# A change to a kernel

A Trainium2 kernel in Tile for eight cores. Each change is traced through the code before it is run; then its result is given, and at the end why.

## The inputs

From the reference program:

~~~python
D_MODEL = 1024
BATCH = 1
SEQ = 2048
DEPTH = 1
N_META = 16
EPS = 1e-6
A_HEADS = 4
A_DK = 128
A_DV = 128
A_CONV = 4
A_CHUNK = 64
A_WK = A_HEADS * A_DK
A_WV = A_HEADS * A_DV
B_HEADS = 4
B_DK = 128
B_DV = 128
B_CHUNK = 16
B_WK = B_HEADS * B_DK
B_WV = B_HEADS * B_DV
PROJ_SPLITS = (A_WK, A_WK, A_WV, A_HEADS, A_HEADS, A_WV, B_WK, B_WK, B_WV, B_WV, D_MODEL, D_MODEL)
PROJ_WIDTH = sum(PROJ_SPLITS)
kernel_name = 'hybrid_gdn_hgrn2_gated_merge'
_first_inputs = setup_float32
_narrow_inputs = setup_float32
~~~

The reference program's inputs, by name, type and shape, before any split over the cores:

~~~text
x: bfloat16 [1, 2048, 1024]
meta_tokens: bfloat16 [16, 1024]
norm_w: bfloat16 [1, 1024]
w_in: bfloat16 [1, 1024, 6152]
conv_w: bfloat16 [1, 4, 1536]
a_log: bfloat16 [1, 4]
dt_bias: bfloat16 [1, 4]
gnorm_a: bfloat16 [1, 128]
gnorm_b: bfloat16 [1, 128]
hgrn_lower_bounds: bfloat16 [1, 512]
w_branch_a: bfloat16 [1, 512, 1024]
w_branch_b: bfloat16 [1, 512, 1024]
w_out: bfloat16 [1, 1024, 1024]
final_norm_w: bfloat16 [1024]
~~~

## The kernel

This version passes the check below.

~~~python
import numpy as np
import ml_dtypes
from concourse import mybir
import concourse.bass as bass
BF = mybir.dt.bfloat16
F32 = mybir.dt.float32
U16 = mybir.dt.uint16
ACT = mybir.ActivationFunctionType
OP = mybir.AluOpType
GROUPS = [list(range(8))]
def input_shard_spec():
    return {}
def _tables():
    p = np.arange(128)
    r, c = p[:, None], p[None, :]
    blk = (r // 32 == c // 32) & (r % 32 < 16) & (c % 32 < 16)
    sel = np.zeros((128, 4))
    for h in range(4):
        sel[32 * h : 32 * h + 16, h] = 1
    cols = [r == c, r <= c, r > c, (r <= c) & blk, (r > c) & blk, np.ones((128, 128)), sel]
    um, lm = [], []
    for s in (2, 4, 8, 16, 32, 64, 128):
        m = (r // s == c // s) & (r % s < s // 2) & (c % s >= s // 2)
        um.append(m)
        lm.append(m.T)
    cat = lambda l: np.concatenate([np.asarray(x, np.float32) for x in l], axis=1).astype(ml_dtypes.bfloat16)
    selm = np.zeros((8, 35, 152), np.float32)
    for q in range(8):
        for m in range(16):
            selm[q, m, 132 + m] = 1
            for h in range(4):
                selm[q, m, 32 * h + m] = 1
        for j in range(3):
            selm[q, 13 + j if q == 0 else 32 + j, 149 + j] = 1
    return cat(cols), cat(um + lm), selm.astype(ml_dtypes.bfloat16)
def kernel(tc, ins, outs):
    nc = tc.nc
    V, S, G, T, SY = nc.vector, nc.scalar, nc.gpsimd, nc.tensor, nc.sync
    cbf, msk, selm = _tables()
    cbf_d = nc.inline_tensor(cbf, name="ctab")
    msk_d = nc.inline_tensor(msk, name="mtab")
    selm_d = nc.inline_tensor(selm, name="selm")
    x_d = ins["x"][0]
    out_d = outs[0][0]
    def bc(ap, shape):
        return ap.to_broadcast(shape)
    with (
        tc.sbuf_pool(name="per", bufs=1) as per,
        tc.sbuf_pool(name="wp", bufs=8) as wp,
        tc.sbuf_pool(name="tp", bufs=2) as tp,
        tc.psum_pool(name="pp", bufs=3) as pp,
        tc.psum_pool(name="sp", bufs=4) as sp,
        tc.psum_pool(name="mp", bufs=1) as mp,
    ):
        cnt = [0, "ld"]
        def stage(n):
            cnt[1] = n
        NB = {"h2": 3, "f4": 2, "h1": 3, "f2": 4, "tmp4": 2, "sf": 2, "st": 2, "lf": 2}
        def T_(shape, dt=BF, pool=per, tag=None):
            cnt[0] += 1
            n = f"{cnt[1]}_{cnt[0]}"
            if tag in NB:
                return pool.tile(shape, dt, name=n, tag=tag, bufs=NB[tag])
            if tag:
                return pool.tile(shape, dt, name=n, tag=tag)
            return pool.tile(shape, dt, name=n)
        def big():
            return T_([128, 512], F32, sp, "sc")
        ph = {"set": None, "bar": None, "cur": []}
        NOSYNC = mybir.DependencyInfo(mybir.DependencyClass.NoSync, mybir.DependencyReason.DATA)
        LE, SG, SI = "natural_log_exp_and_others", "sigmoid_and_others", "silu_and_others"
        def act(st, *args, **kw):
            if ph["set"] != st:
                bar = S.preload_act_table_set(st)
                for i in ph["cur"]:
                    tc.add_manual_dep(bar.ins, i.ins.name, NOSYNC, reason="table set")
                ph.update(set=st, bar=bar, cur=[])
            i = S.activation(*args, **kw)
            tc.add_manual_dep(i.ins, ph["bar"].ins.name, NOSYNC, reason="table set")
            ph["cur"].append(i)
            return i
        WU = T_([128, 512], BF, per, "A3")
        G.memset(WU[:], 1.0)
        pw = T_([128, 512], F32, mp, "mp")
        for i in range(14):
            T.matmul(pw[:], lhsT=WU[:, 0:128], rhs=WU[:], start=True, stop=True)
        AUX = T_([35, 1024], BF, per, "A8")
        V.memset(AUX[:], 0.0)
        X = T_([128, 2, 1024])
        pid = nc.sync.partition_id()
        SY.dma_start(out=X[:], in_=x_d[bass.ds(pid * 256, 256), :].rearrange("(a p) d -> p a d", p=128))
        SY.dma_start(out=AUX[32:35, :], in_=x_d[bass.ds(((pid + 7) & 7) * 256 + 253, 3), :])
        SELM = T_([35, 152])
        SY.dma_start(out=SELM[:], in_=selm_d[bass.ds(pid, 1), :, :].rearrange("o r c -> (o r) c"))
        C = T_([128, cbf.shape[1]])
        S.dma_start(out=C[:], in_=cbf_d[:, :])
        SV = T_([58, 128])
        S.dma_start(out=SV[48:56, :], in_=ins["norm_w"][0].rearrange("(j p) -> j p", p=128))
        S.dma_start(out=AUX[0:16, :], in_=ins["meta_tokens"][:, :])
        G.dma_start(out=SV[0:48, :], in_=ins["conv_w"][0].rearrange("t (j p) -> (t j) p", p=128))
        G.dma_start(out=SV[56:57, :], in_=ins["gnorm_a"][:, :])
        G.dma_start(out=SV[57:58, :], in_=ins["gnorm_b"][:, :])
        WAB = T_([128, 8, 8])
        wv = ins["w_in"][0].rearrange("(k p) c -> p k c", p=128)
        G.dma_start(out=WAB[:], in_=wv[:, :, 1536:1544])
        ALDT = T_([128, 2, 4])
        G.dma_start(out=ALDT[:, 0, :], in_=ins["a_log"][0].partition_broadcast(128))
        G.dma_start(out=ALDT[:, 1, :], in_=ins["dt_bias"][0].partition_broadcast(128))
        def wload(c0):
            w = T_([128, 8, 512], BF, wp, "w")
            SY.dma_start(out=w[:], in_=wv[:, :, c0 : c0 + 512])
            return w
        Wk = wload(512)
        Wf = wload(2568)
        MK = T_([128, msk.shape[1]])
        SY.dma_start(out=MK[:], in_=msk_d[:, :])
        Wv = wload(1024)
        Wq = wload(0)
        Wbq = wload(2056)
        Wi = wload(3080)
        Wz = wload(1544)
        Wg = wload(3592)
        Wga = [wload(4104), wload(4616)]
        Wgb = [wload(5128), wload(5640)]
        def bload(name):
            w = T_([128, 4, 1024], BF, wp, "w")
            SY.dma_start(out=w[:], in_=ins[name][0].rearrange("(k p) c -> p k c", p=128))
            return w
        WBA, WBB = bload("w_branch_a"), bload("w_branch_b")
        WO = []
        for n in range(2):
            w = T_([128, 8, 512], BF, wp, "w")
            SY.dma_start(out=w[:], in_=ins["w_out"][0].rearrange("(k p) c -> p k c", p=128)[:, :, 512 * n : 512 * n + 512])
            WO.append(w)
        FNW = T_([128, 1024])
        G.dma_start(out=FNW[:], in_=ins["final_norm_w"][:].partition_broadcast(128))
        IDN, MLE, MGT, MLEB, MGTB, ONES = (C[:, 128 * i : 128 * i + 128] for i in range(6))
        SEL = C[:, 768:772]
        UM = [MK[:, 128 * i : 128 * i + 128] for i in range(7)]
        LM = [MK[:, 896 + 128 * i : 1024 + 128 * i] for i in range(7)]
        CV = T_([128, 4], F32)
        V.memset(CV[:, 0:1], 1e-6)
        V.memset(CV[:, 1:2], 128e-12)
        V.memset(CV[:, 2:3], 128e-6)
        V.memset(CV[:, 3:4], 1.0)
        SELF = T_([128, 4], F32)
        G.tensor_copy(SELF[:], SEL)
        EPS, EPSA, EPSB, ONE1 = (CV[:, i : i + 1] for i in range(4))
        stage("norm")
        SS = T_([128, 3], F32)
        V.memset(SS[:], 0.0)
        junk = T_([128, 1024], BF, tp, "h2")
        act(LE, junk[:], X[:, 0, :], ACT.Square, accum_out=SS[:, 0:1])
        junk2 = T_([128, 1024], BF, tp, "h2")
        V.scalar_tensor_tensor(junk2[:], X[:, 1, :], 1.0, X[:, 1, :], OP.mult, OP.mult, accum_out=SS[:, 1:2])
        junk3 = T_([128, 1024], BF, tp, "h2")
        act(LE, junk3[0:35, :], AUX[:, :], ACT.Square, accum_out=SS[0:35, 2:3])
        RL = T_([128, 3], F32)
        act(LE, RL[:], SS[:], ACT.Ln, bias=EPS, scale=1.0 / 1024)
        RS = T_([128, 3], F32)
        act(LE, RS[:], RL[:], ACT.Exp, scale=-0.5)
        DG = T_([128, 2, 128])
        for a in range(2):
            V.tensor_scalar(DG[:, a, :], IDN, RS[:, a : a + 1], None, OP.mult)
        SELS = T_([35, 152])
        V.tensor_scalar(SELS[:], SELM[:], RS[0:35, 2:3], None, OP.mult)
        pv = T_([128, 1024], BF, sp, "sc")
        T.transpose(pv[:, 0:58], SV[:, :], IDN[0:58, 0:58])
        SVT = T_([128, 58], F32)
        V.tensor_copy(SVT[:], pv[:, 0:58])
        CW = lambda t, j: SVT[:, 12 * t + j : 12 * t + j + 1]
        NW = lambda k: SVT[:, 48 + k : 49 + k]
        GNA, GNB = SVT[:, 56:57], SVT[:, 57:58]
        XA = T_([128, 8, 408], BF, per, "A11")
        for k in range(8):
            pa = T_([128, 512], F32, sp, "sc")
            T.matmul(pa[:, 0:152], lhsT=AUX[:, 128 * k : 128 * k + 128], rhs=SELS[:, :], start=True, stop=True)
            for a in range(2):
                T.matmul(pa[:, 152 + 128 * a : 280 + 128 * a], lhsT=X[:, a, 128 * k : 128 * k + 128], rhs=DG[:, a, :], start=True, stop=True)
            if k % 2:
                S.activation(XA[:, k, :], pa[:, 0:408], ACT.Copy, scale=NW(k))
            else:
                V.tensor_scalar(XA[:, k, :], pa[:, 0:408], NW(k), None, OP.mult)
        XM = XA[:, :, 0:128]
        XT = XA[:, :, 128:408]
        def projT(w, c, off=24):
            n = 280 - off
            ps = T_([128, 512], F32, pp, "pp")
            for k in range(8):
                T.matmul(ps[:, 0:n], lhsT=w[:, k, 128 * c : 128 * c + 128], rhs=XT[:, k, off:280], start=k == 0, stop=k == 7)
            return ps
        stage("ab")
        pab = T_([128, 512], F32, mp, "mp")
        for i in range(3):
            for k in range(8):
                lt = XM[:, k, :] if i == 2 else XT[:, k, 24 + 128 * i : 152 + 128 * i]
                T.matmul(pab[:, 8 * i : 8 * i + 8], lhsT=lt, rhs=WAB[:, k, :], start=k == 0, stop=k == 7)
        pab3 = pab[:, 0:24].rearrange("p (i c) -> p i c", i=3)
        Y = T_([128, 3, 8], F32)
        V.tensor_scalar(Y[:, :, 0:4], pab3[:, :, 0:4], -1.0, None, OP.mult)
        V.tensor_tensor(Y[:, :, 4:8], pab3[:, :, 4:8], bc(ALDT[:, 1, :].unsqueeze(1), [128, 3, 4]), OP.add)
        YA = T_([128, 3, 8], F32)
        V.scalar_tensor_tensor(YA[:], Y[:], -1.0, Y[:], OP.mult, OP.max)
        act(LE, YA[:], YA[:], ACT.Exp, scale=-1.0)
        act(LE, YA[:], YA[:], ACT.Ln, bias=ONE1)
        SPL = T_([128, 3, 8], F32)
        V.scalar_tensor_tensor(SPL[:], Y[:], 0.0, YA[:], OP.max, OP.add)
        EA = T_([128, 4], F32)
        act(LE, EA[:], ALDT[:, 0, :], ACT.Exp)
        BE = T_([128, 3, 4], F32)
        act(LE, BE[:], SPL[:, :, 0:4], ACT.Exp, scale=-1.0)
        GG = T_([128, 3, 4], F32)
        V.scalar_tensor_tensor(GG[:], SPL[:, :, 4:8], -1.0, bc(EA[:].unsqueeze(1), [128, 3, 4]), OP.mult, OP.mult)
        g9 = T_([128, 9], F32)
        b9 = T_([128, 9], F32)
        for dst, src in ((g9, GG), (b9, BE)):
            V.tensor_copy(dst[:, 0:8].rearrange("p (h a) -> p a h", a=2), src[:, 0:2, :])
            tmp = T_([128, 4], F32, tp, "tmp4")
            V.tensor_tensor(tmp[:], src[:, 2, :], SEL, OP.mult)
            V.reduce_sum(dst[:, 8:9], tmp[:], axis=mybir.AxisListType.X)
        ghi = T_([128, 9])
        V.tensor_copy(ghi[:], g9[:])
        glo = T_([128, 9])
        V.tensor_tensor(glo[:], g9[:], ghi[:], OP.subtract)
        GL = T_([128, 2, 9, 128], BF, per, "A2")
        for i, gs in enumerate((ghi, glo)):
            for ch in range(9):
                V.tensor_scalar(GL[:, i, ch, :], MLEB if ch == 8 else MLE, gs[:, ch : ch + 1], None, OP.mult)
        stage("convk")
        SQ = {n: T_([128, 4, 276], BF, per, "SQ" + n) for n in "qkv"}
        DCW = T_([128, 4096], BF, per, "A9")[:].rearrange("p (i h t c) -> p i h t c", i=2, h=4, t=4)
        def conv_pe(n, w, base, i):
            for h in range(4):
                n0 = 20 * i
                ps = projT(w, h, n0)
                pb = T_([128, 280], BF, tp, "pb")
                S.copy(pb[:, n0:280], ps[:, 0 : 280 - n0])
                pc = T_([128, 512], F32, pp, "pp")
                for t in range(4):
                    T.matmul(pc[:, n0:276], lhsT=DCW[:, i, h, t, :], rhs=pb[:, 1 + n0 + t : 277 + t], start=t == 0, stop=t == 3)
                act(SI, SQ[n][:, h, n0:276], pc[:, n0:276], ACT.Silu)
        def conv_proj(n, w, base):
            for h in range(4):
                ps = projT(w, h, 0)
                j = base + h
                acc = T_([128, 512], F32, tp, "f2")[:, 0:276]
                S.activation(acc, ps[:, 4:280], ACT.Copy, scale=CW(3, j))
                for t in (2, 1, 0):
                    V.scalar_tensor_tensor(acc, ps[:, 1 + t : 277 + t], CW(t, j), acc, OP.mult, OP.add)
                act(SI, SQ[n][:, h, :], acc, ACT.Silu)
        conv_proj("k", Wk, 4)
        for i, base in enumerate((8, 0)):
            for h in range(4):
                for t in range(4):
                    G.tensor_scalar(DCW[:, i, h, t, :], IDN, CW(t, base + h), None, OP.mult)
        KM = T_([128, 4, 32])
        V.memset(KM[:], 0.0)
        V.tensor_copy(KM[:, :, 0:16], SQ["k"][:, :, 0:16])
        stage("knorm")
        KR = SQ["k"][:, :, 20:276]
        K2 = T_([128, 4, 256], BF, per, "A3")
        for h in range(4):
            V.tensor_tensor(K2[:, h, :], KR[:, h, :], KR[:, h, :], OP.mult)
        KM2 = T_([128, 128])
        KMf = KM[:].rearrange("p h t -> p (h t)")
        V.tensor_tensor(KM2[:], KMf, KMf, OP.mult)
        pn = T_([128, 512], F32, mp, "mp")
        for ch in range(8):
            h, a = divmod(ch, 2)
            T.matmul(pn[:, ch : ch + 1], lhsT=K2[:, h, 128 * a : 128 * a + 128], rhs=ONES[:, 0:1], start=True, stop=True)
        T.matmul(pn[:, 8:9], lhsT=KM2[:], rhs=ONES[:, 0:1], start=True, stop=True)
        LNK = T_([128, 9], F32)
        act(LE, LNK[:], pn[:, 0:9], ACT.Ln, bias=EPS)
        RN = T_([128, 9], F32)
        act(LE, RN[:], LNK[:], ACT.Exp, scale=-0.5)
        IRN = T_([128, 9], F32)
        act(LE, IRN[:], LNK[:], ACT.Exp, scale=0.5)
        RNB = T_([128, 9], F32)
        V.tensor_tensor(RNB[:], RN[:], b9[:], OP.mult)
        CC = T_([128, 9], F32)
        V.tensor_tensor(CC[:], RNB[:], RN[:], OP.mult)
        CCN = T_([128, 9], F32)
        V.tensor_scalar(CCN[:], CC[:], -1.0, None, OP.mult)
        def KTc(ch):
            if ch == 8:
                return KMf
            h, a = divmod(ch, 2)
            return SQ["k"][:, h, 20 + 128 * a : 148 + 128 * a]
        def QTc(ch):
            h, a = divmod(ch, 2)
            return SQ["q"][:, h, 20 + 128 * a : 148 + 128 * a]
        stage("decay")
        DT = T_([128, 9, 128], BF, per, "A4")
        EGB = T_([128, 8, 128], BF, per, "A5")
        for q in range(3):
            n = 1 if q == 2 else 4
            ps = big()
            for i in range(2):
                T.matmul(ps[:, 0 : 128 * n], lhsT=MGTB if q == 2 else MGT, rhs=GL[:, i, 4 * q : 4 * q + n, :].rearrange("p c i -> p (c i)"), start=i == 0, stop=i == 1)
            act(LE, DT[:, 4 * q : 4 * q + n, :].rearrange("p c i -> p (c i)"), ps[:, 0 : 128 * n], ACT.Exp)
        for q in range(2):
            ps = big()
            for i in range(2):
                T.matmul(ps[:], lhsT=ONES, rhs=GL[:, i, 4 * q : 4 * q + 4, :].rearrange("p c i -> p (c i)"), start=i == 0, stop=i == 1)
            act(LE, EGB[:, 4 * q : 4 * q + 4, :].rearrange("p c i -> p (c i)"), ps[:], ACT.Exp)
        pst = T_([128, 512], F32, mp, "mp")
        for ci, (m, mb) in enumerate(((MLE, MLEB), (MGT, MGTB), (ONES, None))):
            for i, gs in enumerate((ghi, glo)):
                T.matmul(pst[:, 9 * ci : 9 * ci + 8], lhsT=m, rhs=gs[:, 0:8], start=i == 0, stop=i == 1)
            if mb is not None:
                for i, gs in enumerate((ghi, glo)):
                    T.matmul(pst[:, 9 * ci + 8 : 9 * ci + 9], lhsT=mb, rhs=gs[:, 8:9], start=i == 0, stop=i == 1)
        EC = T_([128, 26], F32)
        act(LE, EC[:], pst[:, 0:26], ACT.Exp)
        EGLE, EGGT, EGT = EC[:, 0:9], EC[:, 9:18], EC[:, 18:26]
        DTC = T_([128, 9, 128])
        G.tensor_tensor(DTC[:], DT[:], bc(MLE.unsqueeze(1), [128, 9, 128]), OP.mult)
        KGT = T_([128, 9], F32)
        V.tensor_tensor(KGT[:], RN[:], EGGT, OP.mult)
        stage("Bf")
        FS = T_([128, 4, 276], F32, per, "A6")
        KA = T_([128, 4, 276])
        for h in range(4):
            ps = projT(Wf, h, 0)
            act(SG, FS[:, h, :], ps[:, 4:280], ACT.Sigmoid)
            act(SG, KA[:, h, :], ps[:, 4:280], ACT.Sigmoid, scale=-1.0)
        stage("Bq")
        QB = T_([128, 4, 256])
        for h in range(4):
            ps = projT(Wbq, h)
            act(SI, QB[:, h, :], ps[:, 0:256], ACT.Silu)
        stage("U")
        U = T_([128, 9, 128])
        L = T_([128, 9, 128])
        X0 = T_([128, 9, 128])
        X1 = T_([128, 9, 128])
        for t in (X0, X1):
            G.tensor_copy(t[:], bc(IDN.unsqueeze(1), [128, 9, 128]))
        NG = [4, 4, 1]
        for q in range(3):
            n = NG[q]
            ps = big()
            for i in range(n):
                ch = 4 * q + i
                T.matmul(ps[:, 128 * i : 128 * i + 128], lhsT=KTc(ch), rhs=KTc(ch), start=True, stop=True)
                V.scalar_tensor_tensor(U[:, ch, :], ps[:, 128 * i : 128 * i + 128], CCN[:, ch : ch + 1], DT[:, ch, :], OP.mult, OP.mult)
            pl = T_([128, 1024], BF, sp, "sc")
            for i in range(n):
                T.transpose(pl[:, 128 * i : 128 * i + 128], U[:, 4 * q + i, :], IDN)
            S.copy(L[:, 4 * q : 4 * q + n, :].rearrange("p c i -> p (c i)"), pl[:, 0 : 128 * n])
        stage("inv")
        def um(m, n):
            return bc(m.bitcast(U16).unsqueeze(1), [128, n, 128])
        def half(t, hh, second):
            v = t.rearrange("p c (b s) -> p c b s", s=2 * hh)
            return v[:, :, :, hh : 2 * hh] if second else v[:, :, :, 0:hh]
        def halfm(m, n, hh, second):
            v = m.bitcast(U16).rearrange("p (b s) -> p b s", s=2 * hh)
            v = v[:, :, hh : 2 * hh] if second else v[:, :, 0:hh]
            return bc(v.unsqueeze(1), [128, n, 64 // hh, hh])
        def ph4(ps, n, hh):
            return ps[:, 0 : 64 * n].rearrange("p (c b s) -> p c b s", c=n, s=hh)
        YS = T_([128, 9, 128])
        G.memset(YS[:], 0.0)
        GR = [(0, 4), (4, 5)]
        for c0, n in GR:
            sl = slice(c0, c0 + n)
            V.copy_predicated(half(X0[:, sl, :], 1, True), halfm(UM[0], n, 1, True), half(U[:, sl, :], 1, True))
            V.copy_predicated(half(X1[:, sl, :], 1, False), halfm(LM[0], n, 1, False), half(L[:, sl, :], 1, False))
        for lv in range(1, 6):
            hh = 1 << lv
            for c0, n in GR:
                if lv > 3:
                    n = 4
                sl = slice(c0, c0 + n)
                ps = big()
                for i in range(n):
                    T.matmul(ps[:, 64 * i : 64 * i + 64], lhsT=L[:, c0 + i, :], rhs=half(X0[:, c0 + i : c0 + i + 1, :], hh, True), start=True, stop=True)
                S.copy(half(YS[:, sl, :], hh, True), ph4(ps, n, hh))
                pz = big()
                for i in range(n):
                    T.matmul(pz[:, 64 * i : 64 * i + 64], lhsT=X1[:, c0 + i, :], rhs=half(YS[:, c0 + i : c0 + i + 1, :], hh, True), start=True, stop=True)
                pzt = big()
                for i in range(n):
                    T.matmul(pzt[:, 64 * i : 64 * i + 64], lhsT=YS[:, c0 + i, :], rhs=half(X1[:, c0 + i : c0 + i + 1, :], hh, False), start=True, stop=True)
                V.copy_predicated(half(X0[:, sl, :], hh, True), halfm(UM[lv], n, hh, True), ph4(pz, n, hh))
                V.copy_predicated(half(X1[:, sl, :], hh, False), halfm(LM[lv], n, hh, False), ph4(pzt, n, hh))
        for c0 in (0, 4):
            ps = big()
            for i in range(4):
                T.matmul(ps[0:64, 64 * i : 64 * i + 64], lhsT=L[64:128, c0 + i, 0:64], rhs=X0[64:128, c0 + i, 64:128], start=True, stop=True)
            ys = T_([64, 4, 64], BF, tp, "ys")
            S.copy(ys[:].rearrange("p c i -> p (c i)"), ps[0:64, 0:256])
            pz = big()
            for i in range(4):
                T.matmul(pz[0:64, 64 * i : 64 * i + 64], lhsT=X1[0:64, c0 + i, 0:64], rhs=ys[:, i, :], start=True, stop=True)
            V.tensor_copy(X0[0:64, c0 : c0 + 4, 64:128], pz[0:64, 0:256].rearrange("p (c i) -> p c i", c=4))
        stage("ktok")
        VK = T_([128, 9, 256], BF, per, "A10")
        AK = T_([128, 9, 256])
        pk = T_([128, 1024], BF, sp, "sc")
        for ch in range(8):
            T.transpose(pk[:, 128 * ch : 128 * ch + 128], KTc(ch), IDN)
        pk3 = pk[:].rearrange("p (c i) -> p c i", c=8)
        V.scalar_tensor_tensor(VK[:, 0:8, 128:256], pk3, -1.0, bc(EGLE[:, 0:8].unsqueeze(2), [128, 8, 128]), OP.mult, OP.mult)
        for ch in range(8):
            S.activation(AK[:, ch, 128:256], pk3[:, ch, :], ACT.Copy, scale=KGT[:, ch : ch + 1])
        pk = T_([128, 1024], BF, sp, "sc")
        T.transpose(pk[:, 0:128], KMf, IDN)
        V.tensor_scalar(VK[:, 8, 128:256], pk[:, 0:128], EGLE[:, 8:9], None, OP.mult)
        V.tensor_scalar(AK[:, 8, 128:256], pk[:, 0:128], KGT[:, 8:9], None, OP.mult)
        stage("Bsc")
        def real(t):
            return t[:, :, 20:276]
        QK = T_([128, 4, 256], BF, per, "A7")
        G.tensor_tensor(QK[:], QB[:], real(KA), OP.mult)
        pd = T_([128, 512], F32, mp, "mp")
        for ch in range(8):
            h, a = divmod(ch, 2)
            T.matmul(pd[:, ch : ch + 1], lhsT=QK[:, h, 128 * a : 128 * a + 128], rhs=ONES[:, 0:1], start=True, stop=True)
        PD = T_([128, 8], F32)
        V.tensor_copy(PD[:], pd[:, 0:8])
        SCT = T_([128, 8, 128])
        for ch in range(8):
            V.tensor_scalar(SCT[:, ch, :], IDN, PD[:, ch : ch + 1], None, OP.mult)
        QC = QB
        V.tensor_tensor(QC[:], QB[:], real(FS), OP.mult)
        FB = real(FS)
        FM = FS[:, :, 0:16]
        for lv in range(7):
            hh = 1 << lv
            nb = 256 // (2 * hh)
            ps = big()
            ka = lambda ch: KA[:, ch // 2, 20 + 128 * (ch % 2) : 148 + 128 * (ch % 2)]
            qc = lambda ch: QC[:, ch // 2, 128 * (ch % 2) : 128 + 128 * (ch % 2)]
            if lv == 6:
                for ch in range(8):
                    T.matmul(ps[0:64, 64 * ch : 64 * ch + 64], lhsT=ka(ch)[:, 0:64], rhs=qc(ch)[:, 64:128], start=True, stop=True)
                S.copy(SCT[0:64, :, 64:128], ps[0:64, :].rearrange("p (c i) -> p c i", c=8))
            else:
                for ch in range(8):
                    T.matmul(ps[:, 64 * ch : 64 * ch + 64], lhsT=ka(ch), rhs=half(qc(ch).unsqueeze(1), hh, True), start=True, stop=True)
                V.copy_predicated(half(SCT[:], hh, True), halfm(UM[lv], 8, hh, True), ph4(ps, 8, hh))
            k4 = real(KA).rearrange("p h (b s) -> p h b s", s=2 * hh)
            q4 = QC[:].rearrange("p h (b s) -> p h b s", s=2 * hh)
            f4 = FB.rearrange("p h (b s) -> p h b s", s=2)
            for h in range(4):
                G.tensor_tensor(k4[:, h, :, 0:hh], k4[:, h, :, 0:hh], bc(f4[:, h, :, 1:2], [128, nb, hh]), OP.mult)
                V.tensor_tensor(q4[:, h, :, hh : 2 * hh], q4[:, h, :, hh : 2 * hh], bc(f4[:, h, :, 0:1], [128, nb, hh]), OP.mult)
            fn = T_([128, 4, nb], F32)
            V.tensor_tensor(fn[:], f4[:, :, :, 0], f4[:, :, :, 1], OP.mult)
            FB = fn[:]
            if lv < 4:
                m4 = KA[:, :, 0:16].rearrange("p h (b s) -> p h b s", s=2 * hh)
                g4 = FM.rearrange("p h (b s) -> p h b s", s=2)
                for h in range(4):
                    G.tensor_tensor(m4[:, h, :, 0:hh], m4[:, h, :, 0:hh], bc(g4[:, h, :, 1:2], [128, 8 // hh, hh]), OP.mult)
                if lv < 3:
                    gn = T_([128, 4, 8 // hh], F32)
                    G.tensor_tensor(gn[:], g4[:, :, :, 0], g4[:, :, :, 1], OP.mult)
                    FM = gn[:]
        DC = FB.rearrange("p h a -> p (h a)")
        KBM = T_([128, 4, 32])
        G.memset(KBM[:], 0.0)
        G.tensor_copy(KBM[:, :, 0:16], KA[:, :, 0:16])
        stage("convv")
        conv_pe("v", Wv, 8, 0)
        stage("vtok")
        VM = T_([128, 4, 32])
        V.memset(VM[:], 0.0)
        G.tensor_copy(VM[:, :, 0:16], SQ["v"][:, :, 0:16])
        pk = T_([128, 1024], BF, sp, "sc")
        for ch in range(8):
            h, a = divmod(ch, 2)
            T.transpose(pk[:, 128 * ch : 128 * ch + 128], SQ["v"][:, h, 20 + 128 * a : 148 + 128 * a], IDN)
        pk3 = pk[:].rearrange("p (c i) -> p c i", c=8)
        for ch in range(8):
            S.activation(VK[:, ch, 0:128], pk3[:, ch, :], ACT.Copy, scale=IRN[:, ch : ch + 1])
        pk = T_([128, 1024], BF, sp, "sc")
        T.transpose(pk[:, 0:128], VM[:].rearrange("p h t -> p (h t)"), IDN)
        V.tensor_scalar(VK[:, 8, 0:128], pk[:, 0:128], IRN[:, 8:9], None, OP.mult)
        stage("convq")
        conv_pe("q", Wq, 0, 1)
        stage("qe")
        QE = T_([128, 8, 256], BF, per, "A7")
        G.tensor_tensor(QE[:, :, 0:128].rearrange("p (h a) i -> p h a i", a=2), SQ["q"][:, :, 20:276].rearrange("p h (a i) -> p h a i", a=2), EGB[:].rearrange("p (h a) i -> p h a i", a=2), OP.mult)
        for ch in range(8):
            V.tensor_scalar(QE[:, ch, 128:256], IDN, EGT[:, ch : ch + 1], None, OP.mult)
        Q2 = T_([128, 4, 256])
        S.activation(Q2[:], SQ["q"][:, :, 20:276], ACT.Square, scale=float(np.sqrt(128e-6)))
        stage("uw")
        UW = T_([128, 9, 256], BF, per, "A1")
        for c0 in (8, 0, 2, 4, 6):
            n = 1 if c0 == 8 else 2
            ps = big()
            for i in range(n):
                ch = c0 + i
                T.matmul(ps[:, 256 * i : 256 * i + 256], lhsT=X0[:, ch, :], rhs=VK[:, ch, :], start=True, stop=True)
            for i in range(n):
                o, src = UW[:, c0 + i, :], ps[:, 256 * i : 256 * i + 256]
                if i:
                    S.activation(o, src, ACT.Copy, scale=RNB[:, c0 + i : c0 + i + 1])
                else:
                    V.tensor_scalar(o, src, RNB[:, c0 + i : c0 + i + 1], None, OP.mult)
        stage("scA")
        for q in range(2):
            ps = big()
            for i in range(4):
                ch = 4 * q + i
                T.matmul(ps[:, 128 * i : 128 * i + 128], lhsT=KTc(ch), rhs=QTc(ch), start=True, stop=True)
                V.scalar_tensor_tensor(AK[:, ch, 0:128], ps[:, 128 * i : 128 * i + 128], RN[:, ch : ch + 1], DTC[:, ch, :], OP.mult, OP.mult)
        stage("PM")
        PM = T_([128, 8, 256], BF, per, "A2")
        for c0 in range(0, 8, 2):
            ps = big()
            for i in range(2):
                T.matmul(ps[:, 256 * i : 256 * i + 256], lhsT=UW[:, c0 + i, 128:256], rhs=AK[:, c0 + i, :], start=True, stop=c0 % 4 == 0)
                if c0 % 4:
                    T.matmul(ps[:, 256 * i : 256 * i + 256], lhsT=IDN, rhs=QE[:, c0 + i, :], start=False, stop=True)
            if c0 % 4:
                S.copy(PM[:, c0 : c0 + 2, :].rearrange("p c i -> p (c i)"), ps[:])
            else:
                V.tensor_tensor(PM[:, c0 : c0 + 2, :].rearrange("p c i -> p (c i)"), QE[:, c0 : c0 + 2, :].rearrange("p c i -> p (c i)"), ps[:], OP.add)
        stage("BM")
        BA = T_([128, 8, 128], BF, per, "A3")
        M1 = T_([128, 4, 128])
        for h in range(4):
            ps = big()
            for a in range(2):
                ch = 2 * h + a
                n = 256 if a == 0 else 128
                T.matmul(ps[:, 256 * a : 256 * a + n], lhsT=AK[:, ch, 128:256], rhs=UW[:, ch, 0:n], start=True, stop=True)
            S.copy(BA[:, 2 * h : 2 * h + 2, :], ps[:].rearrange("p (a x) -> p a x", a=2)[:, :, 0:128])
            V.tensor_tensor(M1[:, h, :], QE[:, 2 * h, 128:256], ps[:, 128:256], OP.add)
        PAY = T_([128, 4096], BF, per, "A9")[:, 0:3072].rearrange("p (h x) -> p h x", h=8)
        ps = big()
        for h in range(4):
            km = T_([128, 128], BF, tp, "km")
            V.tensor_scalar(km[:], AK[:, 8, 128:256], SELF[:, h : h + 1], None, OP.mult)
            T.matmul(ps[:, 128 * h : 128 * h + 128], lhsT=km[:], rhs=UW[:, 8, 0:128], start=True, stop=True)
        S.copy(PAY[:, 0:4, 256:384], ps[:].rearrange("p (h x) -> p h x", h=4))
        ps = big()
        for h in range(4):
            T.matmul(ps[:, 128 * h : 128 * h + 128], lhsT=M1[:, h, :], rhs=PM[:, 2 * h + 1, 128:256], start=True, stop=True)
        S.copy(PAY[:, 0:4, 0:128], ps[:].rearrange("p (h x) -> p h x", h=4))
        ps = big()
        for h in range(4):
            T.matmul(ps[:, 128 * h : 128 * h + 128], lhsT=PM[:, 2 * h + 1, 128:256], rhs=BA[:, 2 * h, :], start=True, stop=True)
        V.tensor_tensor(PAY[:, 0:4, 128:256], BA[:].rearrange("p (h a) x -> p h a x", a=2)[:, :, 1, :], ps[:].rearrange("p (h x) -> p h x", h=4), OP.add)
        stage("Bv")
        VB = T_([128, 2, 512])
        for a in range(2):
            ps = T_([128, 512], F32, pp, "pp")
            for k in range(8):
                T.matmul(ps[:], lhsT=XT[:, k, 24 + 128 * a : 152 + 128 * a], rhs=Wi[:, k, :], start=k == 0, stop=k == 7)
            S.copy(VB[:, a, :], ps[:])
        VBM = T_([128, 512])
        ps = T_([128, 512], F32, pp, "pp")
        for k in range(8):
            T.matmul(ps[:], lhsT=XM[:, k, :], rhs=Wi[:, k, :], start=k == 0, stop=k == 7)
        S.copy(VBM[:], ps[:])
        stage("Bst")
        KTB = T_([128, 9, 128], BF, per, "A8")
        pk = T_([128, 1024], BF, sp, "sc")
        for ch in range(8):
            h, a = divmod(ch, 2)
            T.transpose(pk[:, 128 * ch : 128 * ch + 128], KA[:, h, 20 + 128 * a : 148 + 128 * a], IDN)
        S.copy(KTB[:, 0:8, :].rearrange("p c i -> p (c i)"), pk[:])
        pk = T_([128, 1024], BF, sp, "sc")
        T.transpose(pk[:, 0:128], KBM[:].rearrange("p h t -> p (h t)"), IDN)
        S.copy(KTB[:, 8, :], pk[:, 0:128])
        BB = T_([128, 8, 128])
        for q in range(2):
            ps = big()
            for i in range(4):
                ch = 4 * q + i
                h, a = divmod(ch, 2)
                T.matmul(ps[:, 128 * i : 128 * i + 128], lhsT=KTB[:, ch, :], rhs=VB[:, a, 128 * h : 128 * h + 128], start=True, stop=True)
            S.copy(BB[:, 4 * q : 4 * q + 4, :].rearrange("p c i -> p (c i)"), ps[:])
        ps = big()
        for h in range(4):
            km = T_([128, 128], BF, tp, "km")
            V.tensor_scalar(km[:], KTB[:, 8, :], SELF[:, h : h + 1], None, OP.mult)
            T.matmul(ps[:, 128 * h : 128 * h + 128], lhsT=km[:], rhs=VBM[:, 128 * h : 128 * h + 128], start=True, stop=True)
        S.copy(PAY[:, 4:8, 256:384], ps[:].rearrange("p (h x) -> p h x", h=4))
        DS = T_([128, 4], F32)
        dc2 = DC.rearrange("p (h a) -> p h a", a=2)
        V.tensor_tensor(DS[:], dc2[:, :, 0], dc2[:, :, 1], OP.mult)
        for h in range(4):
            V.tensor_scalar(PAY[:, 4 + h, 0:128], IDN, DS[:, h : h + 1], None, OP.mult)
            V.scalar_tensor_tensor(PAY[:, 4 + h, 128:256], BB[:, 2 * h, :], DC[:, 2 * h + 1 : 2 * h + 2], BB[:, 2 * h + 1, :], OP.mult, OP.add)
        stage("xch")
        RCV = T_([128, 8, 384], BF, per, "A6")
        with tc.collective(replica_groups=GROUPS, shared_outs=[RCV[:]], sems=1) as cc:
            (recv,) = cc.sems
            inc = cc.remote_dma_broadcast_einops(RCV[:], PAY[:], remote_sem=recv, rearrange="R p S f -> S p R f")
            cc.wait_inc(recv, inc, acquire=[RCV[:]])
        CH = T_([128, 8, 128], BF, per, "SQv")
        V.tensor_copy(CH[:, 0, :], RCV[:, 0, 256:384])
        for c in range(7):
            ps = T_([128, 512], F32, mp, "mp")
            T.matmul(ps[:, 0:128], lhsT=RCV[:, c, 0:128], rhs=CH[:, c, :], start=True, stop=True)
            V.tensor_tensor(CH[:, c + 1, :], RCV[:, c, 128:256], ps[:, 0:128], OP.add)
        SIN = T_([128, 8, 128], BF, per, "A5")
        with tc.collective(replica_groups=GROUPS, shared_outs=[SIN[:]], sems=1) as cc:
            (recv,) = cc.sems
            inc = cc.remote_dma_broadcast_einops(SIN[:], CH[:], remote_sem=recv, rearrange="R p S f -> S p R f")
            cc.wait_inc(recv, inc, acquire=[SIN[:]])
        stage("gate")
        ZG = T_([128, 8, 256])
        for i, w in enumerate((Wz, Wg)):
            for h in range(4):
                ps = projT(w, h)
                act(SI, ZG[:, 4 * i + h, :], ps[:, 0:256], ACT.Silu)
        GT = T_([128, 16, 256])
        for i, w in enumerate(Wga + Wgb):
            for h in range(4):
                ps = projT(w, h)
                act(SI, GT[:, 4 * i + h, :], ps[:, 0:256], ACT.Tanh, scale=0.5)
        stage("s1")
        S1 = T_([128, 8, 128], BF, per, "A4")
        ps = big()
        for h in range(4):
            T.matmul(ps[:, 128 * h : 128 * h + 128], lhsT=PM[:, 2 * h, 128:256], rhs=SIN[:, h, :], start=True, stop=True)
        V.tensor_tensor(S1[:, 0:4, :], BA[:].rearrange("p (h a) x -> p h a x", a=2)[:, :, 0, :], ps[:].rearrange("p (h x) -> p h x", h=4), OP.add)
        for h in range(4):
            V.scalar_tensor_tensor(S1[:, 4 + h, :], SIN[:, 4 + h, :], DC[:, 2 * h : 2 * h + 1], BB[:, 2 * h, :], OP.mult, OP.add)
        OINV = T_([128, 128])
        V.memset(OINV[:], 1.0 / 128)
        MIX = T_([128, 8, 256], BF, per, "A6")
        OB = T_([128, 2, 1024], BF, per, "A7")
        YT = T_([128, 8, 256])
        stage("o")
        for br in range(2):
            for a in range(2):
                ps = big()
                for h in range(4):
                    st = (SIN if a == 0 else S1)[:, 4 * br + h, :]
                    ch = 2 * h + a
                    o = ps[:, 128 * h : 128 * h + 128]
                    if br == 0:
                        T.matmul(o, lhsT=UW[:, ch, 0:128], rhs=AK[:, ch, 0:128], start=True, stop=False)
                        T.matmul(o, lhsT=st, rhs=PM[:, ch, 0:128], start=False, stop=True)
                    else:
                        T.matmul(o, lhsT=VB[:, a, 128 * h : 128 * h + 128], rhs=SCT[:, ch, :], start=True, stop=False)
                        T.matmul(o, lhsT=st, rhs=QC[:, h, 128 * a : 128 * a + 128], start=False, stop=True)
                o2 = T_([128, 512], BF, tp, "h1")
                S.activation(o2[:], ps[:], ACT.Square)
                pq = big()
                T.matmul(pq[:], lhsT=OINV[:], rhs=o2[:], start=True, stop=br == 1)
                if br == 0:
                    T.matmul(pq[:], lhsT=ONES, rhs=Q2[:, :, 128 * a : 128 * a + 128], start=False, stop=True)
                rr = T_([128, 512], F32, tp, "f2")
                act(LE, rr[:], pq[:], ACT.Ln, bias=EPSA if br == 0 else EPSB)
                act(LE, rr[:], rr[:], ACT.Exp, scale=-0.5)
                zr = T_([128, 4, 128], F32, tp, "f2")
                (V if a == 0 else G).tensor_tensor(zr[:], rr[:].rearrange("p (h t) -> p h t", h=4), ZG[:, 4 * br : 4 * br + 4, 128 * a : 128 * a + 128], OP.mult)
                V.scalar_tensor_tensor(YT[:, 4 * br : 4 * br + 4, 128 * a : 128 * a + 128], ps[:].rearrange("p (h t) -> p h t", h=4), (GNA, GNB)[br], zr[:], OP.mult, OP.mult)
        stage("br")
        TA = T_([128, 8, 256], BF, per, "A11")
        for br, w in ((0, WBA), (1, WBB)):
            for g in range(4):
                pz = T_([128, 512], F32, pp, "pp")
                for i in range(2):
                    d = 2 * g + i
                    for h in range(4):
                        T.matmul(pz[:, 256 * i : 256 * i + 256], lhsT=w[:, h, 128 * d : 128 * d + 128], rhs=YT[:, 4 * br + h, :], start=h == 0, stop=h == 3)
                gt = GT[:, 8 * br + 2 * g : 8 * br + 2 * g + 2, :]
                z3 = pz[:].rearrange("p (d t) -> p d t", d=2)
                if br == 0:
                    V.scalar_tensor_tensor(TA[:, 2 * g : 2 * g + 2, :], gt, 1.0, z3, OP.add, OP.mult)
                else:
                    tb = T_([128, 2, 256], BF, tp, "h1")
                    V.scalar_tensor_tensor(tb[:], gt, 1.0, z3, OP.add, OP.mult)
                    V.tensor_tensor(MIX[:, 2 * g : 2 * g + 2, :], TA[:, 2 * g : 2 * g + 2, :], tb[:], OP.add)
        for a in range(2):
            stage("wo")
            HR = T_([128, 1024], F32, per, ("A10", "A9")[a])
            sf = T_([128, 2], F32, tp, "sf")
            for n in range(2):
                ps = T_([128, 512], F32, pp, "pp")
                for k in range(8):
                    T.matmul(ps[:], lhsT=MIX[:, k, 128 * a : 128 * a + 128], rhs=WO[n][:, k, :], start=k == 0, stop=k == 7)
                V.scalar_tensor_tensor(HR[:, 512 * n : 512 * n + 512], ps[:], 0.5, X[:, a, 512 * n : 512 * n + 512], OP.mult, OP.add)
                jk = T_([128, 1024], BF, tp, "h2")
                S.activation(jk[:, 0:512], HR[:, 512 * n : 512 * n + 512], ACT.Square, accum_out=sf[:, n : n + 1])
            st_ = T_([128, 1], F32, tp, "st")
            V.tensor_tensor(st_[:], sf[:, 0:1], sf[:, 1:2], OP.add)
            act(LE, st_[:], st_[:], ACT.Ln, bias=EPS, scale=1.0 / 1024)
            act(LE, st_[:], st_[:], ACT.Exp, scale=-0.5)
            V.scalar_tensor_tensor(OB[:, a, :], HR[:], st_[:], FNW[:], OP.mult, OP.mult)
            stage("out")
            for n in range(2):
                EV = T_([128, 8, 512], BF, wp, "w")
                with tc.collective(replica_groups=GROUPS, shared_outs=[EV[:]], sems=1) as cc:
                    (recv,) = cc.sems
                    inc = cc.remote_dma_broadcast_einops(EV[:], OB[:, a, 512 * n : 512 * n + 512], remote_sem=recv, repeat="R p f -> S p R f")
                    cc.wait_inc(recv, inc, acquire=[EV[:]])
                SY.dma_start(out=out_d.rearrange("(r a p) f -> a p r f", r=8, a=2)[a][:, :, 512 * n : 512 * n + 512], in_=EV[:])
~~~

## The check

Each version is built for the chip and then run in the instruction-level simulator with its race detector on. The run must end, and the outputs must be finite and agree with the reference within bounds. A version can fail by a data race, a semaphore race, a deadlock, NaN or inf, wrong values, a read of memory that it has not written, or a refusal by the build. The simulator fills memory that was never written with NaN and refuses most reads of bytes that still belong to an earlier tile. Tile gives a tile its slot at its first write; tiles of one tag take their slots in the order in which the code first writes them, while other ready work may be reordered; a deadlock over slots is found when the kernel is built.

## Change 1, to the kernel above

~~~diff
--- before.py
+++ after.py
@@ -2,6 +2,7 @@
 import ml_dtypes
 from concourse import mybir
 import concourse.bass as bass
+from concourse.replica_groups import CoreAddress, get_dma_mask_from_physical, logical_to_physical_core_id
 BF = mybir.dt.bfloat16
 F32 = mybir.dt.float32
 U16 = mybir.dt.uint16
@@ -82,7 +83,7 @@
         WU = T_([128, 512], BF, per, "A3")
         G.memset(WU[:], 1.0)
         pw = T_([128, 512], F32, mp, "mp")
-        for i in range(14):
+        for i in range(18):
             T.matmul(pw[:], lhsT=WU[:, 0:128], rhs=WU[:], start=True, stop=True)
         AUX = T_([35, 1024], BF, per, "A8")
         V.memset(AUX[:], 0.0)
@@ -158,7 +159,7 @@
         RL = T_([128, 3], F32)
         act(LE, RL[:], SS[:], ACT.Ln, bias=EPS, scale=1.0 / 1024)
         RS = T_([128, 3], F32)
-        act(LE, RS[:], RL[:], ACT.Exp, scale=-0.5)
+        rs_i = act(LE, RS[:], RL[:], ACT.Exp, scale=-0.5)
         DG = T_([128, 2, 128])
         for a in range(2):
             V.tensor_scalar(DG[:, a, :], IDN, RS[:, a : a + 1], None, OP.mult)
@@ -183,11 +184,13 @@
                 V.tensor_scalar(XA[:, k, :], pa[:, 0:408], NW(k), None, OP.mult)
         XM = XA[:, :, 0:128]
         XT = XA[:, :, 128:408]
-        def projT(w, c, off=24):
+        def projT(w, c, off=24, after=None):
             n = 280 - off
             ps = T_([128, 512], F32, pp, "pp")
             for k in range(8):
-                T.matmul(ps[:, 0:n], lhsT=w[:, k, 128 * c : 128 * c + 128], rhs=XT[:, k, off:280], start=k == 0, stop=k == 7)
+                m = T.matmul(ps[:, 0:n], lhsT=w[:, k, 128 * c : 128 * c + 128], rhs=XT[:, k, off:280], start=k == 0, stop=k == 7)
+                if k == 0 and after is not None:
+                    tc.add_manual_dep(m.ins, after.ins.name, NOSYNC, reason="order")
             return ps
         stage("ab")
         pab = T_([128, 512], F32, mp, "mp")
@@ -206,7 +209,7 @@
         SPL = T_([128, 3, 8], F32)
         V.scalar_tensor_tensor(SPL[:], Y[:], 0.0, YA[:], OP.max, OP.add)
         EA = T_([128, 4], F32)
-        act(LE, EA[:], ALDT[:, 0, :], ACT.Exp)
+        tc.add_manual_dep(act(LE, EA[:], ALDT[:, 0, :], ACT.Exp).ins, rs_i.ins.name, NOSYNC, reason="order")
         BE = T_([128, 3, 4], F32)
         act(LE, BE[:], SPL[:, :, 0:4], ACT.Exp, scale=-1.0)
         GG = T_([128, 3, 4], F32)
@@ -597,9 +600,10 @@
             cc.wait_inc(recv, inc, acquire=[RCV[:]])
         CH = T_([128, 8, 128], BF, per, "SQv")
         V.tensor_copy(CH[:, 0, :], RCV[:, 0, 256:384])
+        chain = []
         for c in range(7):
             ps = T_([128, 512], F32, mp, "mp")
-            T.matmul(ps[:, 0:128], lhsT=RCV[:, c, 0:128], rhs=CH[:, c, :], start=True, stop=True)
+            chain.append(T.matmul(ps[:, 0:128], lhsT=RCV[:, c, 0:128], rhs=CH[:, c, :], start=True, stop=True))
             V.tensor_tensor(CH[:, c + 1, :], RCV[:, c, 128:256], ps[:, 0:128], OP.add)
         SIN = T_([128, 8, 128], BF, per, "A5")
         with tc.collective(replica_groups=GROUPS, shared_outs=[SIN[:]], sems=1) as cc:
@@ -615,7 +619,8 @@
         GT = T_([128, 16, 256])
         for i, w in enumerate(Wga + Wgb):
             for h in range(4):
-                ps = projT(w, h)
+                g = 4 * i + h
+                ps = projT(w, h, 24, chain[g - 1] if 1 <= g <= 7 else None)
                 act(SI, GT[:, 4 * i + h, :], ps[:, 0:256], ACT.Tanh, scale=0.5)
         stage("s1")
         S1 = T_([128, 8, 128], BF, per, "A4")
@@ -689,11 +694,24 @@
             act(LE, st_[:], st_[:], ACT.Ln, bias=EPS, scale=1.0 / 1024)
             act(LE, st_[:], st_[:], ACT.Exp, scale=-0.5)
             V.scalar_tensor_tensor(OB[:, a, :], HR[:], st_[:], FNW[:], OP.mult, OP.mult)
-            stage("out")
+        stage("out")
+        EV = [[T_([128, 8, 512], BF, wp, "w") for n in range(2)] for a in range(2)]
+        ov = out_d.rearrange("(r a p) f -> a p r f", r=8, a=2)
+        with tc.collective(replica_groups=GROUPS, shared_outs=[EV[a][n][:] for a in range(2) for n in range(2)], sems=4) as cc:
+            for a in range(2):
+                for arm in tc.SwitchCoreId([mybir.EngineType.Pool], n=128):
+                    me = arm.logical % 8
+                    phys = lambda r: logical_to_physical_core_id(arm.logical - me + r, 0)
+                    mask = lambda r: get_dma_mask_from_physical(phys(r), phys(0))
+                    dst = CoreAddress.from_physical(phys(0))
+                    if me == 0 and a == 0:
+                        cc.wait_entry_barrier(synchronizes=[])
+                    for n in range(2):
+                        if me:
+                            cc.remote_dma(EV[a][n][:, me, :], OB[:, a, 512 * n : 512 * n + 512], remote_sem=cc.sems[2 * a + n], pid=dst.pnc, routing_id=dst.rid, dma_engine_mask=mask(me))
+                        else:
+                            cc.wait_inc(cc.sems[2 * a + n], sum(bin(mask(r)).count("1") for r in range(1, 8)), acquire=[EV[a][n][:]])
+        for a in range(2):
+            SY.dma_start(out=ov[a][:, 0, :], in_=OB[:, a, :])
             for n in range(2):
-                EV = T_([128, 8, 512], BF, wp, "w")
-                with tc.collective(replica_groups=GROUPS, shared_outs=[EV[:]], sems=1) as cc:
-                    (recv,) = cc.sems
-                    inc = cc.remote_dma_broadcast_einops(EV[:], OB[:, a, 512 * n : 512 * n + 512], remote_sem=recv, repeat="R p f -> S p R f")
-                    cc.wait_inc(recv, inc, acquire=[EV[:]])
-                SY.dma_start(out=out_d.rearrange("(r a p) f -> a p r f", r=8, a=2)[a][:, :, 512 * n : 512 * n + 512], in_=EV[:])
+                SY.dma_start(out=ov[a][:, 1:8, 512 * n : 512 * n + 512], in_=EV[a][n][:, 1:8, :])
~~~

### Trace

1. The hunks, in order.
 - An import of `CoreAddress`, `get_dma_mask_from_physical` and `logical_to_physical_core_id`.
 - Warm-up matmuls into `pw` (tag "mp") go from 14 to 18.
 - `rs_i` names the Exp that writes `RS`.
 - `projT` gains `after`, a NoSync edge on its k = 0 matmul.
 - The Exp into `EA` gains a NoSync edge to `rs_i`.
 - The seven `CH` chain matmuls are kept in `chain`.
 - The `GT` loop passes `chain[g - 1]` for g = 1..7.
 - The four output gathers become one collective with four `EV` tiles (tag "w"), four semaphores, arms per core on Pool, and direct sends to core 0. The stores become `ov[a][:, 0, :]` from `OB` and `ov[a][:, 1:8, ...]` from `EV`.

2. Warm-up. Each of the 18 matmuls has `start=True, stop=True` and writes 512 fp32, which is 2048 bytes and one bank. `WU` is written by `G.memset` before any of them. Nothing reads `pw`, and the next "mp" tile, `pab`, takes the slot after release. Four more overwrites change no value.

3. Edge direction. Does `tc.add_manual_dep(m.ins, after.ins.name, ...)` put m after `after`? The passing helper uses `tc.add_manual_dep(i.ins, ph["bar"].ins.name, ...)` for an activation that must follow its table load, so the first argument is the later instruction. `EA` therefore follows `rs_i`. Both are ScalarE activations of set LE, `rs_i` is traced earlier, and `RS` needs only `SS` through `RL`. `RS` never needs `EA`, so no cycle forms.

4. The gate edges. For i = 0, h = 0, g = 0 and there is no edge. For g = 1 the first matmul follows `chain[0]`; for g = 4 (i = 1, h = 0) it follows `chain[3]`; for g = 7 it follows `chain[6]`; g = 8..15 have none. `chain` has seven members, so index 6 is the last and is in range.

5. Can these edges close a cycle? `chain[c]` needs `RCV`, `CH[:, c, :]` and an "mp" slot. `RCV` comes from `PAY`, which needs no gate projection. The "mp" slot needs the previous chain tile's add on VectorE. The gate tiles use "pp", which has three slots and releases them by Tanh. Is a "pp" slot held by a gate while a chain matmul needs it? No: the chain draws on "mp" alone. Both ends of each edge are TensorE, so a queue-order edge is enough, and no data passes across it. `Wga` and `Wgb` are released later than before at worst, and the tiles waiting on them are not needed by the chain.

6. Slots of tag "w". Eight loads fill the eight slots: `Wk, Wf, Wv, Wq, Wbq, Wi, Wz, Wg`. The next eight are `Wga` (2), `Wgb` (2), `WBA`, `WBB` and `WO` (2). The four `EV` tiles then take slots freed by weights of that second round. Four live `EV` tiles need four released tiles; `Wga` and `Wgb` have their last readers in the gate stage, which needs no output collective. Each `EV` is 8 × 512 × 2 = 8192 bytes per partition, the size of `w`, so the pool does not grow and no wait over slots closes on itself.

7. Order inside the collective. The a = 0 arms send `OB[:, 0, ...]`, the a = 1 arms `OB[:, 1, ...]`. Both halves of `OB` are written by VectorE in the loop above, now entirely before this block, and neither depends on it. On core 0 the a = 0 arm waits for the a = 0 pieces, then the a = 1 arm for the rest. Senders wait for nothing from core 0's second arm, so no circle appears.

8. Semaphores. `cc.sems[2 * a + n]` gives 0, 1, 2, 3, one per piece. Core 0 waits for the sum over r = 1..7 of the bits of `mask(r)`, and sender `me` passes `dma_engine_mask=mask(me)`. `phys` uses `arm.logical - me + r`, so sender and receiver compute the same base and the same mask. If each engine in the mask posts one increment, the wait is the full total, which only all seven senders together can meet. This matches the Trainium skill's DMA page, where only the full count shows that all data landed. A partial set cannot reach it.

9. Could a sender write core 0's `EV` slot while core 0 still reads `Wga` there? Core 0 calls `cc.wait_entry_barrier(synchronizes=[])` once, at a = 0; senders call only `cc.remote_dma`. The passing broadcasts show no explicit entry wait either, so the readiness handshake belongs to the collective and its `shared_outs`, which lists all four tiles. The body of `remote_dma` is not printed; the printed lines show no missing wait beyond that.

10. Landing places. Sender `me` writes `EV[a][n][:, me, :]`, 128 × 512, from an equal shape of `OB`. Middle trip me = 4 fills index 4; last is 7. Index 0 is never written. Core 0 stores `EV[:, 1:8, :]` to `ov[a][:, 1:8, ...]`, and index 0 of the output from its own `OB[:, a, :]`, 128 × 1024. Reader and writer agree, and `acquire=[EV[a][n][:]]` precedes the store.

11. Cores 1 to 7 run the same stores. Who writes their `EV`? Nobody: their arms only send to `phys(0)`. Their stores carry what the slot holds, which is old weight data, finite, into their own `out_d`, and row block 0 receives their own `OB`. If the check guards those bytes per core, this read is refused; if every core's output is compared, it differs. The printed lines do not say which core's output is taken. The listing of `EV` in `shared_outs` hands the slot to the new tile on all cores. This question stays open and carries most of the risk.

12. New operands. Sends and stores touch SBUF and DRAM only, bf16 to bf16, so no PSUM access or cast arises. The removed waits were on the four old collectives, replaced one for one by `wait_inc` on core 0.

13. Weighing. No certain fault on core 0: slots, counts, shapes and edges close. The riskiest access is the `EV` read by the final store, closed on core 0 by `wait_inc(..., acquire=[EV[a][n][:]])`; on the other cores it rests on their output not counting. A refused stale read there is the likeliest failure, with wrong values next. The forecast is a narrow pass.

Verdict before the run: it passes the check (chance of passing: 58 in 100).

### Result

The version read memory that it had not written, or went out of bounds.

~~~text
concourse.bass_interp.WorkerFailure: Worker process crashed during simulation: 2 (exit code 1), 4 (exit code 1), 5 (exit code 1), 6 (exit code 1), 7 (exit code 1)
Worker 2 raised RuntimeError: Attempt to read data for sbuf tensor out_342_1955 (id: 171) accessed memory that's potentially conflicting with
- ld_19_173 (line 66, id: 23)
(The other workers' errors are in this exception's `raised`, and on stderr.)
~~~

## Why change 1 failed

Another version passed the same check. Against the failing version:

~~~diff
--- before.py
+++ after.py
@@ -699,7 +699,7 @@
         ov = out_d.rearrange("(r a p) f -> a p r f", r=8, a=2)
         with tc.collective(replica_groups=GROUPS, shared_outs=[EV[a][n][:] for a in range(2) for n in range(2)], sems=4) as cc:
             for a in range(2):
-                for arm in tc.SwitchCoreId([mybir.EngineType.Pool], n=128):
+                for arm in tc.SwitchCoreId([mybir.EngineType.Pool, mybir.EngineType.SP], n=128):
                     me = arm.logical % 8
                     phys = lambda r: logical_to_physical_core_id(arm.logical - me + r, 0)
                     mask = lambda r: get_dma_mask_from_physical(phys(r), phys(0))
@@ -711,7 +711,7 @@
                             cc.remote_dma(EV[a][n][:, me, :], OB[:, a, 512 * n : 512 * n + 512], remote_sem=cc.sems[2 * a + n], pid=dst.pnc, routing_id=dst.rid, dma_engine_mask=mask(me))
                         else:
                             cc.wait_inc(cc.sems[2 * a + n], sum(bin(mask(r)).count("1") for r in range(1, 8)), acquire=[EV[a][n][:]])
-        for a in range(2):
-            SY.dma_start(out=ov[a][:, 0, :], in_=OB[:, a, :])
-            for n in range(2):
-                SY.dma_start(out=ov[a][:, 1:8, 512 * n : 512 * n + 512], in_=EV[a][n][:, 1:8, :])
+                    if me == 0:
+                        SY.dma_start(out=ov[a][:, 0, :], in_=OB[:, a, :])
+                        for n in range(2):
+                            SY.dma_start(out=ov[a][:, 1:8, 512 * n : 512 * n + 512], in_=EV[a][n][:, 1:8, :])
~~~

After the join, every core ran `SY.dma_start(out=ov[a][:, 1:8, ...], in_=EV[a][n][:, 1:8, :])`. Nothing writes `EV` except on core 0: a core with `me` non-zero only calls `cc.remote_dma(EV[a][n][:, me, :], ...)` toward `phys(0)`, and nobody sends to it. No wait supplies bytes: `cc.wait_inc` executes nothing, and a dependent after the join takes the largest arm's count, to which the other arms are padded. Those cores therefore read bytes of an earlier tile. The check's own text gives the rule: the simulator refuses such a read.

The message fits. Counting `T_` calls, `ld_19` is the first `Wga` load, the ninth "w" tile, and `out_342` is an `EV` tile, likely in that tile's slot. Workers 2, 4, 5, 6 and 7 are named and worker 1 is not. Why 3 and 8 are absent is not shown.

Hunk 2 removes the read by moving the stores under `if me == 0:`; hunk 1 adds SP to the switch, the engine that issues those stores. That cures the read, and the pass shows the other cores' stores were not needed for the check. On a chip, those cores would have stored old weights to their output; whether that matters is not settled here.

The trace in hindsight. Step 11 asked the right question, answered "Nobody", and then left it open: "The listing of `EV` in `shared_outs` hands the slot to the new tile on all cores." That was assumed. The check's text says that most reads of bytes still belonging to an earlier tile are refused, and says nothing of exempting a core whose output is not compared. The store outside any arm and the `if me:` send to core 0 alone already settled it, so step 13's "narrow pass" contradicted its own finding. Its remark that the slot holds old, finite weight data is true of the bytes, but the same sentence of the check turns its "If the check guards those bytes per core" into a likely refusal.

Step 7 also treats `wait_inc` as a wait that core 0's arm performs; it is a declaration that gates later accesses of the acquired buffers. Step 12's "replaced one for one by `wait_inc` on core 0" misses that the old broadcasts also filled `EV` on every core, which is what protected the stores in the passing kernel.

To carry over. When an all-core broadcast becomes sends to a single core, check each read of the receive tile left outside the per-core arms: on every core that receives nothing and does not write the tile itself, the tile has no writer, and where its bytes still belong to an earlier tile the simulator refuses most reads, a store's like this one among them, whether or not that core's output is compared.
